# A change to a kernel

A Trainium2 kernel in raw Bass. Each change is traced through the code before it is run; then its result is given, and at the end why.

## The inputs

From the reference program:

~~~python
D_MODEL = 1024
BATCH = 1
SEQ = 1024
DEPTH = 2
DEC_BATCH = 1
DEC_SEQ = 32
PAST_LEN = 512
CHUNK = 64
N_A = DEPTH // 2
N_B = DEPTH - N_A
GLA_HEADS = 4
GLA_DK = D_MODEL // 2 // GLA_HEADS
GLA_DV = D_MODEL // GLA_HEADS
GLA_GATE_RANK = 16
GLA_TAU = 16.0
MLA_HEADS = 8
NOPE_DIM = 128
ROPE_DIM = 64
V_DIM = 128
Q_RANK = 512
KV_RANK = 256
ROPE_THETA = 10000.0
Q_BLOCK = 128
D_FF = 2816
CONV_W = 3
EPS = 1e-6
kernel_name = "yoco_gla_mla_convglu_stream_step"
_drawn_inputs = setup_inputs
def setup_inputs(seed: int = 0) -> dict:
    key = jax.random.key(seed)
    ks = iter(jax.random.split(key, 40))
    def nrm(shape, scale=1.0):
        return scale * jax.random.normal(next(ks), shape, jnp.float32)
    def gain(shape):
        return 1.0 + nrm(shape, 0.02)
    dk, dv = GLA_HEADS * GLA_DK, GLA_HEADS * GLA_DV
    return {
        "x_prompt": nrm((BATCH, SEQ, D_MODEL)),
        "x_sample": nrm((DEC_BATCH, DEC_SEQ, D_MODEL)),
        "state_gla": nrm((N_A, DEC_BATCH, GLA_HEADS, GLA_DK, GLA_DV)),
        "state_ffn_conv": nrm((DEPTH, DEC_BATCH, CONV_W - 1, D_FF)),
        "cache_mla_ckv": nrm((DEC_BATCH, PAST_LEN, KV_RANK)),
        "cache_mla_kpe": nrm((DEC_BATCH, PAST_LEN, ROPE_DIM)),
        "norm_mix": gain((DEPTH, D_MODEL)),
        "norm_ffn": gain((DEPTH, D_MODEL)),
        "w_ffn_in": nrm((DEPTH, D_MODEL, 2 * D_FF), D_MODEL ** -0.5),
        "ffn_conv_w": nrm((DEPTH, CONV_W, D_FF), CONV_W ** -0.5),
        "ffn_conv_b": nrm((DEPTH, D_FF), 0.02),
        "w_ffn_out": nrm((DEPTH, D_FF, D_MODEL), 0.5 * D_FF ** -0.5),
        "w_gla_in": nrm((N_A, D_MODEL, 2 * dk + 2 * dv), D_MODEL ** -0.5),
        "w_gla_a1": nrm((N_A, D_MODEL, GLA_GATE_RANK), D_MODEL ** -0.5),
        "w_gla_a2": nrm((N_A, GLA_GATE_RANK, dk), GLA_GATE_RANK ** -0.5),
        "b_gla_a": nrm((N_A, dk), 0.1),
        "gla_out_norm": gain((N_A, GLA_DV)),
        "w_gla_out": nrm((N_A, dv, D_MODEL), 0.5 * dv ** -0.5),
        "w_mla_dq": nrm((N_B, D_MODEL, Q_RANK), D_MODEL ** -0.5),
        "mla_q_norm": gain((N_B, Q_RANK)),
        "w_mla_uq": nrm((N_B, Q_RANK, MLA_HEADS * (NOPE_DIM + ROPE_DIM)), Q_RANK ** -0.5),
        "mla_qn_norm": gain((N_B, NOPE_DIM)),
        "mla_qp_norm": gain((N_B, ROPE_DIM)),
        "w_mla_out": nrm((N_B, MLA_HEADS * V_DIM, D_MODEL), 0.5 * (MLA_HEADS * V_DIM) ** -0.5),
        "kv_stream_norm": gain((D_MODEL,)),
        "w_mla_dkv": nrm((D_MODEL, KV_RANK + ROPE_DIM), D_MODEL ** -0.5),
        "mla_kv_norm": gain((KV_RANK,)),
        "w_mla_ukv": nrm((KV_RANK, MLA_HEADS * (NOPE_DIM + V_DIM)), KV_RANK ** -0.5),
        "mla_kn_norm": gain((NOPE_DIM,)),
        "mla_kp_norm": gain((ROPE_DIM,)),
    }
def setup_inputs(seed=0):
    import zlib
    import numpy as np
    out = dict(_drawn_inputs(seed))
    spreads = {}
    factors = {'cache_mla_kpe': 3.42,
     'ffn_conv_b': 6.778,
     'gla_out_norm': 8.0,
     'mla_q_norm': 8.0,
     'mla_qn_norm': 8.0,
     'mla_qp_norm': 30.233,
     'kv_stream_norm': 2.774,
     'mla_kv_norm': 3.056,
     'mla_kn_norm': 8.0,
     'mla_kp_norm': 9.134}
    for name, (base, spread) in spreads.items():
        noise = np.random.default_rng([zlib.crc32(name.encode()), seed]).standard_normal(out[name].shape)
        drawn = base * np.exp(spread * noise) if base else spread * noise
        out[name] = __import__('jax').numpy.asarray(drawn.astype(out[name].dtype))
    for name, factor in factors.items():
        out[name] = (out[name] * factor).astype(out[name].dtype)
    return out
~~~

## The kernel

This version passes the check below. Parts that the changes do not touch are left out, as marked.

~~~python
from contextlib import ExitStack
import numpy as np
import concourse.bass as bass
from concourse import mybir
F32 = mybir.dt.float32
F32R = mybir.dt.float32r
U32 = mybir.dt.uint32
ALU = mybir.AluOpType
ACT = mybir.ActivationFunctionType
AX = mybir.AxisListType
P = 128
D = 1024
KD = D // P
SEQ, DEC, PAST = 1024, 32, 512
T = SEQ + DEC
TC = T // 3
NCH = T // TC
EPS = 1e-6
GH, DK, DV, GRANK = 4, 128, 256, 16
GRP = 128
NG = SEQ // GRP
LEVELS = (64, 32, 16, 8, 4, 2, 1)
TAU = 16.0
MH, NOPE, ROPE, QR, KVR = 8, 128, 64, 512, 256
NKEY = SEQ + PAST + DEC
# ... lines 26 to 33 left out
ND = 8
# ... lines 35 to 38 left out
TH = T // 2
# ... lines 40 to 43 left out
TOK = [(t * P, P) for t in range(NG)] + [(SEQ, DEC)]
# ... lines 45 to 48 left out
def constants():
# ... lines 50 to 53 left out
        half, first, r = ROPE // 2, m // ROPE * ROPE, m % ROPE
        c[first + (r + half) % ROPE, 2 * P + m] = -1.0 if r < half else 1.0
        c[first:first + ROPE, 3 * P + m] = 1.0
    masks = np.zeros((P, len(LEVELS) * 64), np.uint32)
    for n, h in enumerate(LEVELS):
        for j in range(P):
            for col in range(64):
                masks[j, n * 64 + col] = j // (2 * h) == col // h and j % (2 * h) < h
    pos = np.concatenate([np.arange(SEQ), PAST + np.arange(DEC)]).astype(np.float32)
    half = ROPE // 2
    inv = np.float32(10000.0) ** (-np.arange(half, dtype=np.float32) * np.float32(2.0) / np.float32(ROPE))
    ang = (pos[None, :] * inv[:, None]).astype(np.float32)
    table = np.concatenate([np.tile(np.cos(ang), (4, 1)), np.tile(np.sin(ang), (4, 1))], axis=1)
    return c, masks, table.astype(np.float32)
def build(nc, A, O):
    ctx = ExitStack()
    with ctx:
        base = (nc.sbuf_base + 31) // 32 * 32
        def at(name, shape, col, dt=F32):
            return nc.alloc_sbuf_tensor_at(name, shape, dt, offset=base + 4 * col)
        xT = at("xT", [P, KD, T], 0)
# ... lines 75 to 80 stand in the diff
        wraw = [at(f"wraw{s}", [P, WC], W + (2 + s) * WC) for s in range(2)]
        wlo = [at(f"wlo{s}", [P, WC], W + (2 + s) * WC, F32R) for s in range(2)]
        R = W + 4 * WC
        SM = R + 18272
        ident = at("ident", [P, P], SM)
        ones = at("ones", [P, P], SM + P)
        rot = at("rot", [P, P], SM + 2 * P)
        masks = at("masks", [P, 7 * 64], SM + 3 * P, U32)
        par = at("par", [P, 4, P], SM + 3 * P + 448)
        epsc = at("epsc", [P, 1], SM + 7 * P + 448)
        ebl = at("ebl", [P, NG + 1], SM + 7 * P + 448 + 8)
        mx = at("mx", [P, 2], SM + 7 * P + 448 + 24)
        nb = at("nb", [P, 2], SM + 7 * P + 448 + 32)
        ls = at("ls", [P, 2], SM + 7 * P + 448 + 40)
        rl = at("rl", [P, 2], SM + 7 * P + 448 + 48)
        scrap = at("scrap", [P, 2], SM + 7 * P + 448 + 56)
        csv = at("csv", [P, 2, 88], SM - 176)
        nr = at("nr", [P, T], SM - 176 - T)
        bones = at("bones", [P, P], SM + 3 * P)
        SQ_AT = {1: (R + 10752, R + 10752 + 6 * TC), 2: (R, R + 6 * TC), 3: (R, R + 16008)}
        sq_of = {n: (at(f"sqr{n}", [P, 6, TC], a), at(f"sqt{n}", [P, 4, TC], b)) for n, (a, b) in SQ_AT.items()}
        def sq_row(n, row):
            return sq_of[n][0][:, row, :] if row < 6 else sq_of[n][1][:, row - 6, :]
        xs = at("xs", [P, 9, D], R)
        prow = at("prow", [P, 4, P], R + 9 * D)
        sq0a = at("sq0a", [P, KD // 2, TC], W)
        sq0b = at("sq0b", [P, KD // 2, TC], R + 9 * D + 12 * P)
        pmix = at("pmix", [2 * KD, P], R + 9 * D + 12 * P + KD * TC)
        a1raw = at("a1raw", [P, KD * GRANK], R + 8 * T + 19 * DV + 4 * T)
        a1lo = at("a1lo", [P, KD * GRANK], R + 8 * T + 19 * DV + 4 * T, F32R)
        a1hi = at("a1hi", [P, KD * GRANK], R + 8 * T + 19 * DV + 4 * T + KD * GRANK, F32R)
        A1 = (a1hi, a1raw, a1lo)
        gq = at("gq", [P, 2, T], R)
        gahi = at("gahi", [P, 2, T], R, F32R)
        gqd = at("gqd", [P, T], R + 2 * T)
        ge = at("ge", [P, T], R + 3 * T)
        gkd = at("gkd", [P, T], R + 4 * T)
        gsr = at("gsr", [P, 2, T], R + 3 * T)
        gP = at("gP", [P, T], R + 5 * T)
        gV = at("gV", [P, 9, DV], R + 6 * T)
        go = at("go", [P, 2, T], R + 6 * T + 9 * DV)
        galo = at("galo", [P, 2, T], R + 6 * T + 9 * DV, F32R)
        gkT = at("gkT", [P, 9, P], R + 6 * T + 9 * DV)
        gS0 = at("gS0", [P, DV], R + 8 * T + 9 * DV)
        gS = at("gS", [P, 9, DV], R + 8 * T + 10 * DV)
        gb = at("gb", [P, GH, T], R + 8 * T + 19 * DV)
        ZK = 5 * GRANK
        za = at("za", [ZK, GH * DK], R + 9 * D + 4 * P)
        zah = at("zah", [ZK, GH * DK], R + 9 * D + 8 * P, F32R)
        zs = at("zs", [ZK, T], R + 6 * T, F32R)
        zab = [at(f"zab{h}", [P, T], R + n * T) for h, n in enumerate((3, 2, 5, 4))]
        zcm = at("zcm", [P, T], R + 6 * T + 9 * DV)
        fg = [at(f"fg{i}", [P, T + 8], 6144 + i * (T + 8)) for i in range(2)]
        fc = at("fc", [P, T], R + 16896)
        sm = [at(f"sm{i}", [P, 2 + DEC], R + 16896 + T + i * (DEC + 8)) for i in range(2)]
        HB = HK * TH
        hflat = at("hflat", [P, 2 * KD * TH + KD * TH], R + HB)
        T_AT = {"T3": (R, R + HB), "T4": (R + 7 * HB, R + 2 * HB),
                "T1": (R + 6 * HB, R + 3 * HB), "T2": (R + 5 * HB, R + 4 * HB)}
        t_hi = {n: at(f"{n}hi", [P, HK, TH], a, F32R) for n, (a, _) in T_AT.items()}
        t_lo = {n: at(f"{n}lo", [P, HK, TH], b, F32R) for n, (_, b) in T_AT.items()}
        t_raw = {n: hflat[:, b - R - HB:b - R].rearrange("p (k t) -> p k t", k=HK) for n, (_, b) in T_AT.items()}
        EXTRA = ("S2", "S3", "S4")
        s_raw = [at(f"s_raw{i}", [P, 3 * QB], (1 - i) * 3072) for i in range(2)]
        s_lo = [at(f"s_lo{i}", [P, 3 * QB], (1 - i) * 3072, F32R) for i in range(2)]
        s_hi = [at(f"s_hi{i}", [P, 3 * QB], (1 - i) * 3072 + 3 * QB, F32R) for i in range(2)]
        fcr = at("fcr", [P, 2 * QB], R + 16896, F32R)
        GA_AT = [T_AT[n] for n in ("T2", "T2", "T1")]
        fahi = [at(f"fahi{i}", [P, 2, T], GA_AT[i][0], F32R) for i in range(NG2)]
        falo = [at(f"falo{i}", [P, 2, T], GA_AT[i][1], F32R) for i in range(NG2)]
# ... lines 151 to 165 left out
        cqh = at("cqh", [P, 4, T], H, F32R)
        cql = at("cql", [P, 4, T], H + 4 * T, F32R)
        cqs = at("cqs", [P, 4, T], H + 4 * T)
        HL = H + 8 * T
# ... lines 170 to 192 left out
        K_AT, KL_AT = (W + 2048 - NKEY, H), (W + 4096, H + NKEY)
        Q_AT = (R + 2 * NKEY + KT * P, H + 2 * NKEY)
        V_AT = (R + 2 * NKEY, H + 2 * NKEY + 2 * T)
        P_AT = (R + 2 * NKEY + KT * P + 2 * T, H + 2 * NKEY + 2 * T + KT * P)
# ... lines 197 to 207 left out
        AT = H + 2 * NKEY + 4 * T + KT * P
# ... lines 209 to 216 left out
        ys = at("ys", [P, 9, D], H)
        css = at("css", [88, 2, P], H + 9 * D)
        ps = ctx.enter_context(nc.psum_tensor("ps", [P, 8, 512], F32))
# ... lines 220 to 229 left out
        def S(name):
            name = SECOND[name][0] if name in SECOND else name
            if name not in sems:
                sems[name] = ctx.enter_context(nc.semaphore(name))
            return sems[name]
# ... lines 235 to 279 left out
        A_BANKS, B_BANKS, C_BANKS = (0, 1, 2), (3, 4, 5), (6, 7)
# ... lines 281 to 284 left out
        PIECES = [(0, 0, TC, 0), (1, 0, TC, TC), (2, 0, SEQ - 2 * TC, 2 * TC), (2, SEQ - 2 * TC, DEC, SEQ + 2)]
# ... lines 286 to 300 left out
        def norm_add_pool(pool, n, j, k):
# ... lines 302 to 308 left out
            pool.tensor_tensor(total, sq_row(n, ring_row(q, 0)) if k == 1 else total, sq_row(n, ring_row(q, k)),
                               ALU.add).then_inc(S("sq_added"), 1)
# ... lines 311 to 388 left out
        def norm_lo_dve(dve, m, j, ks=range(POOL_LO, KD)):
            for k in ks:
                dve.wait_ge(S("h_hi"), KD * (NCH * m + j) + k + 1)
                dve.tensor_tensor(like_raw(hl[:, k, tc(j)], m, j), raw_row(m, j, k),
                                  like_raw(hh[:, k, tc(j)].bitcast(F32), m, j), ALU.subtract).then_inc(S("h_lo_dve"), 1)
# ... lines 394 to 398 left out
        def down_norm_dve(dve, before, n, m, row, banks, after=None, first=0):
# ... lines 400 to 409 left out
        def norm_hi_act(act, m, j, k):
            act.wait_ge(S("h32"), KD * (NCH * m + j) + k + 1)
            act.activation(like_raw(hh[:, k, tc(j)], m, j), raw_row(m, j, k), ACT.Copy).then_inc(S("h_hi"), 1)
# ... lines 413 to 416 left out
        def norm_lo_pool(pool, m, j, k):
            pool.wait_ge(S("h_hi"), KD * (NCH * m + j) + k + 1)
            pool.tensor_tensor(like_raw(hl[:, k, tc(j)], m, j), raw_row(m, j, k),
                               like_raw(hh[:, k, tc(j)].bitcast(F32), m, j), ALU.subtract).then_inc(S("h_lo"), 1)
# ... lines 421 to 445 left out
        def down_pe(pe, c, before, a_hi, a_lo, bufs=None, ready=None, banks=C_BANKS,
                    after=None, by_chunk=True):
# ... lines 448 to 463 left out
        def down_add(dve, before, i, j, m, banks):
            dve.wait_ge(S("down_mm"), before + i + 1)
            dve.tensor_tensor(xT[:, m, tc(j)], xT[:, m, tc(j)], ps[:, banks[i % len(banks)], 0:TC], ALU.add)\
               .then_inc(S("down_added"), 1)
        def down_dve(dve, before, banks=C_BANKS, by_chunk=True):
# ... lines 469 to 490 left out
        hhf = at("hhf", [P, KD * T], H, F32R)
        hf32 = at("hf32", [P, KD * T], H)
# ... lines 493 to 506 left out
        def xblock(name):
# ... lines 508 to 511 left out
            return hh[:, rows, cols], h32[:, rows, cols], hl[:, rows, cols]
        def side(n, f):
# ... lines 514 to 516 left out
            if n == "S4":
                at_ = (2 * (f % 2) + 1) * T + TH
                return hh[:, 2 * (f % 2), cols], hf32[:, at_:at_ + QB], hh[:, 2 * (f % 2) + 1, cols]
            r_ = 0 if n == "S2" else 2
            return hl[:, r_, cols], h32[:, r_ + 1, cols], hl[:, r_ + 1, cols]
# ... lines 522 to 585 left out
        def sp_block(sp, layer, name, part):
# ... lines 587 to 593 left out
            else:
                odd = name == "X11"
                sp.wait_ge(S(f"a_stored{int(odd)}"), nth(f"a_stored{int(odd)}", 16 * (NFG * layer + 4 * part + 4 + (not odd))))
                first, t0 = ND * part + (1 if odd else 2), TH if name == "X22" else 0
                src = A["s_a"][first:first + ND - 1:2, :, t0:t0 + TH].rearrange("q p t -> p q t")
# ... lines 599 to 694 left out
        def pe_ffn_start(pe, c, n, m, b0):
            wv = w_views(c[0], 0, KD, 2 * P)
            pe.wait_ge(S("w_lo"), c[1] + 1)
            for j in range(NCH):
                for part, banks in enumerate((A_BANKS, B_BANKS)):
                    if part == 1 and j == 0:
                        pe.wait_ge(S("down_added"), 2 + 24 * b0)
                    for k in range(KD):
                        if part == 0:
                            row_ready(pe, m, j, k)
                        last = mm3(ps[:, banks[j], 0:TC], [v[:, k, part * P:(part + 1) * P] for v in wv],
                                   (hh[:, k, tc(j)], hl[:, k, tc(j)]), k == 0, k == KD - 1)
# ... lines 707 to 720 left out
        def pe_unit_ffn(pe, layer, c, f):
# ... lines 722 to 726 left out
            def x_part(k0, t0):
                return [lambda k, s, v=v: v[:, k0 + k, t0 + s * HH:t0 + (s + 1) * HH] for v in (hh, hl)]
# ... lines 729 to 846 left out
        def pe_down_ffn(pe, layer, c, before, g, after=None, banks=C_BANKS):
# ... lines 848 to 861 left out
        def act_ffn(act, layer, c0, m):
# ... lines 863 to 877 left out
            def gate_first():
# ... lines 879 to 881 left out
                for j in range(NCH):
                    act.activation(fg[0][:, 2 + j * TC:2 + (j + 1) * TC], ps[:, A_BANKS[j], 0:TC], ACT.Copy)
                act.activation(sm[0][:, 2:2 + DEC], ps[:, A_BANKS[2], TC - DEC:TC], ACT.Copy).then_inc(S("gate_taken"), 1)
# ... lines 885 to 988 left out
        def dve_ffn(dve, layer, c0, b0, m):
            cv = par[:, 1 + layer, :]
            def s_sums(f):
# ... lines 992 to 1008 left out
                dve.tensor_tensor(w[2], w[2], w[3], ALU.add).then_inc(S("s_sum"), 1)
# ... lines 1010 to 1064 left out
            def gate_left(f):
# ... lines 1066 to 1070 left out
                dve.tensor_tensor(v, two_of(first_left) if f == 2 else v, two(U_DOWN), ALU.add).then_inc(S("summed"), 1)
            def up_right(f):
                left, right = [two_of(a_rows(f)[:, n, :]) for n in range(2)]
                dve.wait_ge(S("snap"), cnt("snap", layer, f, 3))
                dve.tensor_tensor(right, left, two(U_SIDE), ALU.add).then_inc(S("summed"), 1)
            def up_left(f):
# ... lines 1077 to 1079 left out
                dve.tensor_tensor(left, left, two(U_DOWN), ALU.add).then_inc(S("summed"), 1)
            def gate_right(f):
                v = two_of(fg[f % 2][:, 2 + TH:2 + T])
                if f == 1:
                    dve.wait_ge(S("snap"), cnt("snap", layer, f, 2))
                    dve.wait_ge(S("prod"), cnt("prod", layer, f, ORDER(f).index("P5") + 1))
                    dve.tensor_tensor(v, v, two(U_EARLY), ALU.add).then_inc(S("conv_step"), 1)
# ... lines 1087 to 1089 left out
                dve.tensor_tensor(v, v, two(U_SIDE), ALU.add).then_inc(S("summed"), 1)
            def STEPS(f):
                return 3 * (NF * layer + f) + layer + 1
            def conv(f, between=None):
                g, s_ = fg[f % 2], sm[f % 2]
                steps = STEPS(f)
                if f:
                    dve.wait_ge(S("summed"), cnt("summed", layer, f, 4))
                    dve.tensor_copy(s_[:, 2:2 + DEC], g[:, 2 + SEQ:2 + T])
# ... lines 1099 to 1101 left out
                dve.tensor_scalar(fc[:, :], g[:, 2:2 + T], cv[:, f + 2 * NF:f + 2 * NF + 1],
                                  cv[:, f + 3 * NF:f + 3 * NF + 1], ALU.mult, ALU.add).then_inc(S("conv_step"), 1)
                dve.wait_ge(S("conv_step"), steps + 1)
                dve.scalar_tensor_tensor(fc[:, 0:SEQ], g[:, 1:1 + SEQ], cv[:, f + NF:f + NF + 1], fc[:, 0:SEQ],
                                         ALU.mult, ALU.add).then_inc(S("conv_step"), 1)
                dve.scalar_tensor_tensor(fc[:, SEQ:T], s_[:, 1:1 + DEC], cv[:, f + NF:f + NF + 1], fc[:, SEQ:T],
                                         ALU.mult, ALU.add).then_inc(S("conv_step"), 1)
# ... lines 1109 to 1114 left out
                dve.scalar_tensor_tensor(fc[:, 0:SEQ], g[:, 0:SEQ], cv[:, f:f + 1], fc[:, 0:SEQ], ALU.mult, ALU.add)
                dve.wait_ge(S("conv_step"), steps + 3)
                dve.scalar_tensor_tensor(fc[:, SEQ:T], s_[:, 0:DEC], cv[:, f:f + 1], fc[:, SEQ:T],
                                         ALU.mult, ALU.add).then_inc(S("conv"), 1)
# ... lines 1119 to 1135 left out
            def into_x(f, n):
# ... lines 1137 to 1144 left out
                for m, half, bank in places:
                    row = two_of(xT[:, PAIRS[p][m], half * TH:(half + 1) * TH])
                    last = dve.tensor_tensor(row, row, two(bank), ALU.add)
                last.then_inc(S("summed"), 1)
            def first_add(i):
# ... lines 1150 to 1153 left out
                dve.tensor_tensor(xT[:, m, tc(j)], xT[:, m, tc(j)], ps[:, FIRST_BANKS[i % 6], 0:TC], ALU.add)\
# ... lines 1155 to 1334 left out
        def level_cols(hl_):
            return T if 2 * hl_ <= DEC else SEQ
# ... lines 1337 to 1350 left out
        def pe_gla_t(pe, j):
            wv = views((a1hi, a1lo), 0, KD, GRANK)
            for k in range(KD):
                row_ready(pe, 0, j, k)
                last = mm3(ps[0:GRANK, B_BANKS[j], 0:TC], [v[:, k, :] for v in wv],
                           (hh[:, k, tc(j)], hl[:, k, tc(j)]), k == 0, k == KD - 1)
            last.then_inc(S("t_mm"), 1)
        def pe_gla_z(pe, j, heads):
            pe.wait_ge(S("t_sb"), 2 * (j + 1))
            for h in heads:
                z_bank_free(pe, j, h)
                pe.matmul(ps[:, Z_BANKS[j][h], 0:TC], zah[:, h * DK:(h + 1) * DK], zs[:, tc(j)],
                          start=True, stop=True).then_inc(S("z_mm"), 1)
        def pe_gla_qk(pe, c, i, j):
            wv = w_views(c[0], 0, KD, 2 * DK)
            for k in range(KD):
                last = mm3(ps[:, (A_BANKS, B_BANKS)[i][j], 0:TC], [v[:, k, i * DK:(i + 1) * DK] for v in wv],
                           (hh[:, k, tc(j)], hl[:, k, tc(j)]), k == 0, k == KD - 1)
            last.then_inc(S("qk_mm"), 1)
        def pe_gla_head(pe, h, banks, after=None):
            def v_unit(t):
                if t == 0:
                    pe.wait_ge(S("w_lo"), gc(h, 1)[1] + 1)
# ... lines 1374 to 1383 stand in the diff
                    nc.tensor.matmul(out, xl_, wv_[0][:, k, :], start=False, stop=False)
                    last_ = nc.tensor.matmul(out, xh_, wv_[1][:, k, :], start=False, stop=(k == KD - 1))
                last_.then_inc(S("v_mm"), 1)
            def level(n_):
                hl_ = LEVELS[n_]
                pe.wait_ge(S("lvl_qk"), h * 7 + n_ + 1)
                pe.wait_ge(S("lvl_P"), h * 9 + n_ + 2)
                for g in range(NG):
                    rhs = gqd[:, g * GRP:(g + 1) * GRP].rearrange("p (b u t) -> p b u t", u=2, t=hl_)[:, :, 1, :]
                    out_ = ps[:, C_BANKS[0], g * 64:(g + 1) * 64].rearrange("p (b t) -> p b t", t=hl_)
                    last_ = pe.matmul(out_, gkd[:, g * GRP:(g + 1) * GRP], rhs, start=True, stop=True)
                if 2 * hl_ <= DEC:
                    rhs = gqd[:, SEQ:T].rearrange("p (b u t) -> p b u t", u=2, t=hl_)[:, :, 1, :]
                    out_ = ps[0:DEC, C_BANKS[1], 0:DEC // 2].rearrange("p (b t) -> p b t", t=hl_)
                    last_ = pe.matmul(out_, gkd[:, SEQ:T], rhs, start=True, stop=True)
                last_.then_inc(S("lvl_mm"), 1)
            v_unit(0)
            pe.wait_ge(S("qk_sb"), h * 6 + 6)
            pe.wait_ge(S("z_min"), NCH * GH)
            pe.wait_ge(S("down_added"), h * 24 + 2)
            for g in range(NG):
                cols = slice(g * GRP, (g + 1) * GRP)
                last = pe.matmul(ps[:, C_BANKS[g // 4], (g % 4) * P:(g % 4 + 1) * P],
                                 gq[:, 1, cols], gq[:, 0, cols], start=True, stop=True)
            last.then_inc(S("diag_mm"), 1)
            v_unit(1)
            pe.wait_ge(S("lvl_P"), h * 9 + 1)
            pe.matmul(ps[0:DEC, C_BANKS[0], 0:DEC], gq[:, 1, SEQ:T], gq[:, 0, SEQ:T],
                      start=True, stop=True).then_inc(S("diag_mm"), 1)
            for n_ in range(len(LEVELS)):
                level(n_)
                v_unit(2 + n_)
            def r_unit(i, j, between=None):
                wv_ = w_views(gc(h, 2)[0], 0, KD, DV)
# ... lines 1418 to 1424 stand in the diff
                    last_ = mm3(ps[:, A_BANKS[j], 0:TC], [v[:, k, i * P:(i + 1) * P] for v in wv_],
                                (hh[:, k, tc(j)], hl[:, k, tc(j)]), k == 0, k == KD - 1)
                    if k == KD - 1:
                        last_.then_inc(S("r_mm"), 1)
                    if between is not None:
                        between(k)
            r_unit(0, 0)
            r_unit(0, 1)
            pe.wait_ge(S("kdec"), h + 1)
            pe.wait_ge(S("lvl_P"), h * 9 + 9)
            for g, (t0, n) in enumerate(TOK):
                last = pe.transpose(ps[0:n, KT_BANKS[g // 4], (g % 4) * P:(g % 4 + 1) * P],
# ... lines 1437 to 1443 stand in the diff
                if g >= 2:
                    pe.wait_ge(S("state"), h * 9 + g - 1)
                pe.matmul(ps[:, STATE_BANKS[g % 2], 0:DV], gkT[0:n, g, :], gV[0:n, g, :], start=True, stop=True)\
                  .then_inc(S("state_mm"), 1)
            state_step(0)
            state_step(1)
            r_unit(0, 2, lambda k: state_step(k + 2) if k + 2 <= NG else None)
            pe.wait_ge(S("qb"), h + 1)
            for r_ in range(6):
                vt, part = r_ // 3, r_ % 3
                if r_ >= 2:
                    pe.wait_ge(S("o_sb"), h * 6 + r_ - 1)
                groups = (range(0, 4), range(4, 8), range(8, 9))[part]
                for g in groups:
                    t0, n = TOK[g]
                    out = ps[:, C_BANKS[r_ % 2], (g % 4) * P:(g % 4) * P + n]
                    vc = slice(vt * P, (vt + 1) * P)
                    last = pe.matmul(out, gV[0:n, g, vc], gP[0:n, t0:t0 + n], start=True, stop=(g == 0))
                    if g > 0:
                        if r_ < 3:
                            pe.wait_ge(S("state"), h * 9 + g)
                        s0 = gS0[:, vc] if g == NG else gS[:, g - 1, vc]
                        last = pe.matmul(out, s0, gqd[:, t0:t0 + n], start=False, stop=True)
# ... lines 1467 to 1518 left out
        def act_gla_qk(act, n, i, j):
            act.wait_ge(S("qk_mm"), n)
            act.activation(gq[:, i, tc(j)], ps[:, (A_BANKS, B_BANKS)[i][j], 0:TC], ACT.Copy,
# ... lines 1522 to 1529 left out
        def act_gla_start(act):
            def t_copy(j):
                act.wait_ge(S("t_mm"), j + 1)
                if j == 0:
                    act.wait_ge(S("z_mask"), 1)
# ... lines 1535 to 1572 left out
            for h in range(GH):
                z_abs(2, h)
            z_soft(2, 0)
            act_gla_qk(act, 6, 1, 2)
            for h in range(1, GH):
                z_soft(2, h)
            act_gla_decays(act, 0, 0)
        def act_gla_head(act, h, final=False):
            act.dma_start(gS0[:, :], A["state_gla"][0, 0, bass.ds(h, 1)].rearrange("h d v -> d (h v)"))\
               .then_inc(S("s0_loaded"), 16)
            def v_copy(t):
                act.wait_ge(S("v_mm"), h * 9 + t + 1)
                n = TOK[t][1]
                act.activation(gV[0:n, t, :], ps[0:n, A_BANKS[t % 3], 0:DV], ACT.Copy)\
                   .then_inc(S("v_sb"), 1)
            v_copy(0)
            v_copy(1)
            for n_ in range(1, len(LEVELS)):
                act_gla_decays(act, h, n_)
                v_copy(n_ + 1)
                if n_ == 2:
# ... lines 1594 to 1600 stand in the diff
            act.activation(ebl[:, 0:NG], bh[:, 0:SEQ].rearrange("p (g t) -> p g t", t=GRP)[:, :, GRP - 1],
                           ACT.Exp, scale=1.0 / TAU)
            act.activation(ebl[:, NG:NG + 1], bh[:, T - 1:T], ACT.Exp, scale=1.0 / TAU).then_inc(S("end_b"), 1)
            def silu(i, j):
                act.wait_ge(S("r_mm"), h * 6 + 3 * i + j + 1)
                act.activation(gsr[:, i, tc(j)], ps[:, A_BANKS[j], 0:TC], ACT.Silu).then_inc(S("r_silu"), 1)
            for i, (g0, ng, n) in enumerate(((0, 4, P), (4, 4, P), (8, 1, DEC))):
                act.wait_ge(S("kT_mm"), h * 3 + i + 1)
                act.activation(gkT[0:n, g0:g0 + ng, :],
                               ps[0:n, KT_BANKS[i], 0:ng * P].rearrange("p (g d) -> p g d", d=P),
                               ACT.Copy).then_inc(S("kT_sb"), 1)
            silu(0, 0)
            silu(0, 1)
            act_split(act, gc(h, 3), WC)
            silu(0, 2)
            act.wait_ge(S("state"), h * 9 + 9)
            for out, g in ((O["gla_prompt"], NG - 1), (O["gla_sample"], NG)):
                act.dma_start(out[0, 0, bass.ds(h, 1)].rearrange("h d v -> d (h v)"), gS[:, g, :])\
                   .then_inc(S("state_out"), 16)
            for r_ in range(6):
                vt, part = r_ // 3, r_ % 3
                t0, n = ((0, 512), (512, 512), (SEQ, DEC))[part]
                act.wait_ge(S("o_mm"), h * 6 + r_ + 1)
                act.activation(go[:, vt, t0:t0 + n], ps[:, C_BANKS[r_ % 2], 0:n], ACT.Copy)\
                   .then_inc(S("o_sb"), 1)
                act.wait_ge(S("o_sb"), h * 6 + r_ + 1)
                act.activation(gq[:, vt, t0:t0 + n], go[:, vt, t0:t0 + n], ACT.Square).then_inc(S("o_sq"), 1)
            log_exp_table(act)
            for j in range(NCH):
                act.wait_ge(S("o_sum_mm"), h * NCH + j + 1)
                act.activation(gq[:, 0, tc(j)], ps[:, B_BANKS[j], 0:TC], ACT.Ln, bias=epsc[:, 0:1],
                               scale=1.0 / DV).then_inc(S("o_ln"), 1)
# ... lines 1633 to 1667 left out
        def dve_gla_head(dve, h, final, between=None):
# ... lines 1669 to 1689 left out
            def lvl_P(n_):
# ... lines 1691 to 1694 left out
                if 2 * hl_ <= DEC:
                    dve.copy_predicated(
                        gP[0:DEC, SEQ:T].rearrange("p (b u t) -> p b u t", u=2, t=hl_)[:, :, 1, :],
                        m[0:DEC, 0:DEC // 2].rearrange("p (b t) -> p b t", t=hl_),
                        ps[0:DEC, C_BANKS[1], 0:DEC // 2].rearrange("p (b t) -> p b t", t=hl_))
                dve.copy_predicated(
                    gP[:, 0:SEQ].rearrange("p (b u t) -> p b u t", u=2, t=hl_)[:, :, 1, :]
                    .rearrange("p (g b) t -> p g b t", g=NG),
                    m.rearrange("p (o b t) -> p o b t", o=1, t=hl_).broadcast_to([P, NG, 64 // hl_, hl_]),
                    ps[:, C_BANKS[0], :].rearrange("p (g b t) -> p g b t", g=NG, t=hl_))\
# ... lines 1705 to 1709 left out
                last = dve.tensor_tensor(v, ps[:, C_BANKS[i], :].rearrange("p (g t) -> p g t", t=P),
                                         ident[:, :].rearrange("p (o t) -> p o t", o=1).broadcast_to([P, 4, P]),
                                         ALU.mult)
            last.then_inc(S("lvl_P"), 1)
            lvl_e(1)
            dve.wait_ge(S("diag_mm"), h * 2 + 2)
            dve.tensor_tensor(gP[0:DEC, SEQ:T], ps[0:DEC, C_BANKS[0], 0:DEC], ident[0:DEC, 0:DEC], ALU.mult)\
               .then_inc(S("lvl_P"), 1)
            dve.wait_ge(S("lvl_P"), h * 9 + 2)
            for n_ in range(len(LEVELS)):
                lvl_P(n_)
                if n_ + 1 < len(LEVELS):
                    lvl_qk(n_ + 1)
                if n_ + 2 < len(LEVELS):
                    lvl_e(n_ + 2)
                if between is not None:
                    between(n_)
            dve.wait_ge(S("lvl_qk"), h * 7 + 7)
            for v, b, n in ((ge[:, 0:SEQ], bh[:, 0:SEQ], GRP), (ge[:, SEQ:T], bh[:, SEQ:T], DEC)):
                v, b = v.rearrange("p (g t) -> p g t", t=n), b.rearrange("p (g t) -> p g t", t=n)
                last = dve.tensor_tensor(v, b[:, :, n - 1:n].broadcast_to(list(v.shape)), b, ALU.subtract)
# ... lines 1731 to 1736 stand in the diff
            dve.wait_ge(S("s0_loaded"), h * 16 + 16)
            dve.wait_ge(S("state_out"), h * 32 + 16)
            for g in range(NG + 1):
                dve.wait_ge(S("state_mm"), h * 9 + g + 1)
                src = ps[:, STATE_BANKS[g % 2], 0:DV]
                if g == 0:
                    dve.tensor_copy(gS[:, 0, :], src).then_inc(S("state"), 1)
                else:
                    dve.wait_ge(S("state"), h * 9 + g)
                    old = gS0[:, :] if g == NG else gS[:, g - 1, :]
                    dve.scalar_tensor_tensor(gS[:, g, :], old, ebl[:, g:g + 1], src, ALU.mult, ALU.add)\
                       .then_inc(S("state"), 1)
            for j in range(NCH):
                dve.wait_ge(S("o_root"), h * NCH + j + 1)
                for i in range(2):
                    last = dve.scalar_tensor_tensor(go[:, i, tc(j)], go[:, i, tc(j)],
                                                    par[:, 0, R_GON + i:R_GON + i + 1],
                                                    gq[:, 0, tc(j)], ALU.mult, ALU.mult)
                last.then_inc(S("o_normed"), 1)
            for j in range(NCH):
                dve.wait_ge(S("o_normed"), h * NCH + j + 1)
# ... lines 1758 to 1771 left out
        def dve_gla(dve):
# ... lines 1773 to 1776 left out
            def z_min(j, h):
                dve.wait_ge(S("z_abs"), GH * j + h + 1)
                dve.tensor_scalar(gb[:, h, tc(j)], ps[:, Z_BANKS[j][h], 0:TC],
                                  par[:, 0, R_BA + h:R_BA + h + 1], 0.0, ALU.add, ALU.min).then_inc(S("z_min"), 1)
# ... lines 1781 to 1785 left out
            def z_scan(j, h):
                u = GH * j + h
                dve.wait_ge(S("z_log"), u + 1)
                dve.wait_ge(S("z_mask"), 4)
                dve.tensor_tensor_scan(gb[:, h, scan_cols(j)], zcm[:, scan_cols(j)], gb[:, h, scan_cols(j)], 0.0,
                                       ALU.mult, ALU.add).then_inc(S("z_scan"), 1)
# ... lines 1792 to 1830 left out
        def pool_gla_head(pool, h, final=False):
            split_parts(pool, gc(h, 2), range(8), 8)
            pool_split(pool, gc(h, 3), WC)
            for j in range(NCH):
                pool.wait_ge(S("o_sq"), h * 6 + 4 + j)
                pool.tensor_tensor(gq[:, 0, tc(j)], gq[:, 0, tc(j)], gq[:, 1, tc(j)], ALU.add).then_inc(S("o_pair"), 1)
            for j in range(NCH):
                pool.wait_ge(S("ga_hi"), h * NCH + j + 1)
                pool.tensor_tensor(galo[:, 0, tc(j)], go[:, 0, tc(j)], gahi[:, 0, tc(j)].bitcast(F32),
                                   ALU.subtract).then_inc(S("ga_lo"), 1)
            if not final:
                pool_split(pool, gc(h, 4), WC)
        def pool_gla(pool):
            def x_pairs(j):
                for i in range(KD // 2):
                    pool.wait_ge(S("sq0"), KD * j + 2 * i + 2)
                    pool.tensor_tensor(x_square(2 * i), x_square(2 * i), x_square(2 * i + 1), ALU.add)\
                        .then_inc(S("sq0_pair"), 1)
            x_pairs(0)
            pool_split(pool, chunk(0), KD * GRANK, A1)
            pool_split(pool, gc(0, 0), WC)
            norm_out_pool(pool, 0, [0])
            pool.wait_ge(S("x_mm"), 2 * (NG + 1))
            pool.memset(zs[:, :].bitcast(F32), 0.0).then_inc(S("z_mask"), 1)
            x_pairs(2)
            pool.wait_ge(S("par_mm"), 2)
            pool.memset(zcm[:, :], 1.0).then_inc(S("z_mask"), 1)
            pool.wait_ge(S("z_mask"), 2)
            pool.memset(zcm[:, 0:SEQ].rearrange("p (g t) -> p g t", t=GRP)[:, :, 0:1], 0.0).then_inc(S("z_mask"), 1)
            pool.memset(zcm[:, SEQ:SEQ + 1], 0.0).then_inc(S("z_mask"), 1)
            norm_out_pool(pool, 0, [1, 2])
            pool_split(pool, gc(0, 1), WC)
            with pool.Fori(0, GH - 1) as h:
                pool_gla_head(pool, h)
                pool_split(pool, gc(h, 5), WC)
            pool_gla_head(pool, GH - 1, True)
        def sp_gla_qk(sp, h):
            c = gc(h, 0)
            v = w3(c[0], KD, 2 * DK)
            sp_load(sp, c, [(v[:, :, 0:DK], w_gla[:, :, bass.ds(h * DK, DK)]),
                            (v[:, :, DK:2 * DK], w_gla[:, :, bass.ds(h * DK + QK, DK)])])
        def sp_gla_v(sp, h):
            c = gc(h, 1)
            sp_load(sp, c, halves(w3(c[0], KD, DV), w_gla[:, :, bass.ds(h * DV + 2 * QK, DV)]))
        def sp_gla_rd(sp, h):
            sp.wait_ge(S("qk_mm"), h * 6 + 6)
            c = gc(h, 2)
            sp_load(sp, c, halves(w3(c[0], KD, DV), w_gla[:, :, bass.ds(h * DV + (2 * QK + GH * DV), DV)]))
            sp.wait_ge(S("v_mm"), h * 9 + 9)
            c = gc(h, 3)
            sp_load(sp, c, halves(w3(c[0], 2, D), w_gout[:, bass.ds(h * 2, 2), :]))
        MLA_N = (KVR, P, 2 * P, 2 * P)
        MLA_ROW = (R_KVS, R_KVS, R_MIX + KD, R_MIX + KD)
        def scale_dve(dve, i, ks=range(KD)):
            slot, _, loads, _ = chunk(C_MLA + i)
# ... lines 1886 to 2001 left out
        def pe_unit(pe, i):
# ... lines 2003 to 2019 left out
            elif kind == "v":
                wv = kv_view(slot)
                for t in range(2 * j, min(2 * j + 2, KT)):
                    m = min(P, NKEY - t * P)
                    out = ps[0:m, bank, (t % 2) * 2 * P:(t % 2 + 1) * 2 * P]
                    for k in range(2):
                        xh_, xl_ = chi[:, k, t * P:t * P + m], clo[:, k, t * P:t * P + m]
                        nc.tensor.matmul(out, xh_, wv[0][:, k, 2 * P:4 * P], start=(k == 0), stop=False)
                        nc.tensor.matmul(out, xl_, wv[0][:, k, 2 * P:4 * P], start=False, stop=False)
                        last = nc.tensor.matmul(out, xh_, wv[1][:, k, 2 * P:4 * P], start=False, stop=(k == 1))
# ... lines 2030 to 2096 left out
        def dve_unit(dve, i):
# ... lines 2098 to 2108 left out
            elif kind == "v":
# ... lines 2110 to 2115 left out
                else:
                    last = dve.tensor_copy(vst[0:DEC, :, 12:13, :], src[0:DEC, :, 0:1, :])
                last.then_inc(S("unit_dve"), 1)
            elif kind == "r":
# ... lines 2120 to 2127 left out
                dve.tensor_tensor(v, v, arp[:, :], ALU.add).then_inc(S("rope_sum"), 1)
# ... lines 2129 to 2145 left out
        def load_v(sp, h):
# ... lines 2147 to 2149 left out
            sp.dma_start(av[h % 2][0:DEC, KT - 1, :], A["s_v"][h][0:DEC, n:n + P])\
# ... lines 2151 to 2155 left out
        def sp_prep(sp, p):
# ... lines 2157 to 2174 left out
            def v_out():
                wait_taken(sp, (p, "v", 0, 6))
                for hp in range(2):
                    sp.dma_start(A["s_v"][2 * p + hp][:, 0:(KT - 1) * P], vst[:, hp, 0:KT - 1, :].rearrange("p t v -> p (t v)"))\
                      .then_inc(S("v_left"), 16)
                    sp.dma_start(A["s_v"][2 * p + hp][0:DEC, (KT - 1) * P:KT * P], vst[0:DEC, hp, KT - 1, :])\
# ... lines 2181 to 2216 left out
        ATT = [(t * P, P, 0, P * (t + 1)) for t in range(NG)] + [(SEQ, DEC, SEQ, PAST + DEC)]
# ... lines 2218 to 2374 left out
        def act_att(act):
# ... lines 2376 to 2378 left out
            for s in range(NS + 2):
# ... lines 2380 to 2389 left out
                if 1 <= s <= NS:
                    t = STEPS[s - 1][1]
                    m = ATT[t][1]
                    for r_ in range(ROUNDS[s - 1]):
# ... lines 2394 to 2399 left out
                        if t == NG and r_ == ROUNDS[s - 1] - 1:
                            nt -= 1
                            act.activation(buf[0:DEC, i0 + nt, 0:m], ps[0:DEC, bank, nt * P:nt * P + m], ACT.Copy)
# ... lines 2403 to 2431 left out
        def dve_att(dve):
            def add(s, place):
# ... lines 2434 to 2437 left out
            for s in range(NS + 2):
                if s < NS:
# ... lines 2440 to 2444 left out
                    if t < NG:
                        dve.memset(flat[0:64, c0 + nk - 64:c0 + nk], MASKED).then_inc(S("masked"), 1)
                        dve.wait_ge(S("masked"), sum(t_ < NG for _, t_ in STEPS[:s + 1]))
# ... lines 2448 to 2450 left out
                add(s, 0)
# ... lines 2452 to 2458 left out
                early = s < NS and STEPS[s][1] == NG
                if early:
                    add(s, 1)
# ... lines 2462 to 2469 left out
                if not early:
                    add(s, 1)
# ... lines 2472 to 2498 left out
        SWAPS = [(0, 512), (512, 512), (SEQ, DEC)]
        OUT_AT = {(2, 0): (0, 1), (2, 1): (2, 3), (2, 2): (4, 5), (3, 0): (6, 7), (3, 1): (8,)}
        def pe_mla(pe):
            pe.wait_ge(S("w_lo"), C_MLA + 1)
            wv = w_views(C_MLA % 2, 0, KD, KVR)
            for j in range(NCH):
                for i in range(2):
                    for k in range(KD):
                        if i == 0:
                            row_ready(pe, 2, j, k)
                        last = mm3(ps[:, (A_BANKS, B_BANKS)[i][j], 0:TC], [v[:, k, i * P:(i + 1) * P] for v in wv],
                                   (hh[:, k, tc(j)], hl[:, k, tc(j)]), k == 0, k == KD - 1)
# ... lines 2511 to 2517 left out
            for j in range(NCH):
                for k in range(KD):
                    last = mm3(ps[:, A_BANKS[j], 0:TC], [v[:, k, :] for v in wv],
                               (hh[:, k, tc(j)], hl[:, k, tc(j)]), k == 0, k == KD - 1)
# ... lines 2522 to 2529 left out
            for r_ in range(3):
                if r_ == 2:
                    pe.wait_ge(S("kpe_sb"), 1)
                for t in range(4):
# ... lines 2534 to 2536 left out
                    else:
                        last = pe.transpose(ps[:, A_BANKS[0], t * P:(t + 1) * P], kst[:, t, :], ident[:, :])
                last.then_inc(S("cache_mm"), 1)
            def kpe_sums():
# ... lines 2541 to 2543 left out
                for j in range(NCH):
                    last_ = pe.matmul(ps[:, A_BANKS[j], 0:TC], ones[0:ROPE, :], kq[0:ROPE, tc(j)], start=True, stop=True)
                last_.then_inc(S("kpe_mm"), 1)
            def swap(part):
# ... lines 2548 to 2553 left out
                t0, n = SWAPS[part]
                pe.matmul(ps[:, C_BANKS[part % 2], 0:n], rot[:, :], kpe[:, t0:t0 + n], start=True, stop=True)\
                  .then_inc(S("kpe_mm"), 1)
            def out_turn(t):
                t0, n = TOK[t]
# ... lines 2559 to 2564 left out
                for i_ in range(2):
                    pe.transpose(ps[0:n, bank, i_ * P:(i_ + 1) * P], cqr[:, 2 + i_, t0:t0 + n], ident[:, :])
                pe.transpose(ps[0:n, bank, KVR:CP], kpe[0:ROPE, t0:t0 + n], ident[0:ROPE, 0:ROPE]).then_inc(S("out_mm"), 1)
            for i in range(4):
# ... lines 2569 to 2578 left out
                for j in range(NCH):
                    for k in range(KD):
                        last = mm3(ps[:, (B_BANKS, A_BANKS)[i % 2][j], 0:TC],
                                   [v[:, k, (i % 2) * P:(i % 2 + 1) * P] for v in wv],
                                   (hh[:, k, tc(j)], hl[:, k, tc(j)]), k == 0, k == KD - 1)
# ... lines 2584 to 2609 left out
        def act_mla(act):
            split_scaled_act(act, 1)
            for i in range(2):
                act.wait_ge(S("ckv_mm"), i + 1)
                for j in range(NCH):
                    bank = (A_BANKS, B_BANKS)[i][j]
# ... lines 2616 to 2621 left out
            for j in range(NCH):
                last = act.activation(kpe[:, tc(j)], ps[:, A_BANKS[j], 0:TC], ACT.Copy)
# ... lines 2624 to 2634 left out
            act.activation(kph[:, SEQ:SEQ + PAST], ps[:, A_BANKS[0], 0:PAST], ACT.Copy)
            act.activation(khl[0:ROPE, SEQ:SEQ + PAST], ps[0:ROPE, A_BANKS[0], 0:PAST], ACT.Copy)\
# ... lines 2637 to 2642 left out
            for j in range(NCH):
                last = act.activation(kq[:, tc(j)], ps[:, A_BANKS[j], 0:TC], ACT.Ln,
# ... lines 2645 to 2654 left out
            def cq_copy(i):
# ... lines 2656 to 2659 left out
                for j in range(NCH):
                    last = act.activation(cqr[:, i, tc(j)], ps[:, (B_BANKS, A_BANKS)[i % 2][j], 0:TC], ACT.Copy)
# ... lines 2662 to 2670 left out
            for t, (t0, n) in enumerate(TOK):
# ... lines 2672 to 2720 left out
        def dve_mla(dve):
            for i in (1, 2):
                scale_dve(dve, i)
            for r_ in range(3):
                dve.wait_ge(S("latent_hi"), r_ + 1)
                cached = slice(SEQ, SEQ + PAST)
                src, hi, lo = (ps[:, C_BANKS[r_], 0:PAST], chi[:, r_, cached], clo[:, r_, cached]) if r_ < 2 else \
                    (ps[ROPE:P, A_BANKS[0], 0:PAST], kph[ROPE:P, cached], khl[ROPE:P, cached])
# ... lines 2729 to 2738 left out
            for part, (t0, n) in enumerate(SWAPS):
                dve.wait_ge(S("kpe_mm"), part + 3)
                dve.tensor_tensor(kq[:, t0:t0 + n], ps[:, C_BANKS[part % 2], 0:n],
                                  cos[:, 1, t0:t0 + n], ALU.mult).then_inc(S("kpe_done"), 1)
            dve.tensor_tensor(kpe[:, :], kpe[:, :], cos[:, 0, :], ALU.mult).then_inc(S("kpe_done"), 1)
            dve.wait_ge(S("kpe_done"), 5)
            dve.tensor_tensor(kpe[:, :], kpe[:, :], kq[:, :], ALU.add).then_inc(S("kpe_done"), 1)
# ... lines 2746 to 2786 left out
        def pool_mla(pool):
# ... lines 2788 to 2799 left out
            for j in range(NCH):
                for i in (0, 2):
                    pool.wait_ge(S("cq_sq"), i // 2 + 1)
                    pool.wait_ge(S("cq_sq_dve"), i // 2 + 1)
                    pool.tensor_tensor(cqs[:, i, tc(j)], cqs[:, i, tc(j)], cqs[:, i + 1, tc(j)], ALU.add)\
# ... lines 2805 to 2810 left out
        def sp_mla(sp):
# ... lines 2812 to 2836 left out
            sp.dma_start(O["ckv_sample"][0], ost[2][0:DEC, 2, 0:KVR]).then_inc(S("outs_left"), 16)
            sp.dma_start(O["kpe_sample"][0], ost[2][0:DEC, 2, KVR:CP]).then_inc(S("outs_left"), 16)
# ... lines 2839 to 2848 left out
        def x_last():
            t0, n = TOK[NG]
            return xT[:, :, t0:t0 + n], ps[:, 2, 0:KD * n].rearrange("p (k t) -> p k t", t=n)
        def x_tile(t, half):
            t0, n = TOK[t]
            return (xT[:, 4 * half:4 * half + 4, t0:t0 + n],
# ... lines 2855 to 2863 left out
        def y_pe(pe, u):
            t, half, _, _ = Y_UNITS[u]
            t0, n = TOK[t]
# ... lines 2867 to 2871 left out
            for i in range(4):
                last = pe.transpose(ps[0:n, u % 6, i * P:(i + 1) * P], xT[:, 4 * half + i, t0:t0 + n], ident[:, :])
# ... lines 2874 to 2888 left out
        def _(sp):
            def x_load(tiles):
                for t in tiles:
                    t0, n = TOK[t]
                    src = A["x_prompt"][0, t0:t0 + n, :] if t < NG else A["x_sample"][0]
# ... lines 2894 to 2938 left out
            def y_left(units):
                for t, half, name, count in units:
                    t0, n = TOK[t]
                    cols = slice(half * 512, (half + 1) * 512)
                    sp.wait_ge(S(name), count)
                    dst = O["y_prompt"][0, t0:t0 + n, cols] if t < NG else O["y_sample"][0, :, cols]
# ... lines 2945 to 2993 left out
        def _(dve):
# ... lines 2995 to 3008 left out
            x_copies(range(6, NG))
            dve.wait_ge(S("x_mm"), 2 * (NG + 1))
# ... lines 3011 to 3019 left out
        def _(pe):
            pe.wait_ge(S("consts"), 32)
            def x_turn(t):
                t0, n = TOK[t]
                if t % 3 == 0:
                    pe.wait_ge(S(f"x_loaded{t // 3}"), 3 * 16)
                for half in range(2):
                    if 2 <= t < NG:
                        pe.wait_ge(S("x_turned"), 2 * t + half - 3)
                    for i in range(4):
                        k = 4 * half + i
                        out = ps[:, 4 + (2 * t + half) % 4, i * n:(i + 1) * n] if t < NG else ps[:, 2, k * n:(k + 1) * n]
# ... lines 3032 to 3056 left out
OUTPUTS = [("y_prompt", (1, SEQ, D)), ("y_sample", (1, DEC, D)), ("gla_prompt", (1, 1, GH, DK, DV)),
           ("ffn_prompt", (2, 1, 2, FF)), ("ckv_prompt", (1, SEQ, KVR)), ("kpe_prompt", (1, SEQ, ROPE)),
           ("gla_sample", (1, 1, GH, DK, DV)), ("ffn_sample", (2, 1, 2, FF)),
           ("ckv_sample", (1, DEC, KVR)), ("kpe_sample", (1, DEC, ROPE))]
# ... lines 3061 to 3078 left out
~~~

## The check

Each version is built for the chip and then run in the instruction-level simulator with its race detector on. The run must end, and the outputs must be finite and agree with the reference within bounds. A version can fail by a data race, a semaphore race, a deadlock, NaN or inf, wrong values, a read of memory that it has not written, or a refusal by the build. The simulator fills memory that was never written with NaN and refuses most reads of bytes that still belong to an earlier tile.

## Change 1, to the kernel above

~~~diff
--- before.py
+++ after.py
@@ -75,6 +75,7 @@
         H = KD * T
         hh = at("hh", [P, KD, T], H, F32R)
         hl = at("hl", [P, KD, T], H + KD * T, F32R)
+        hhl = at("hhl", [P, 2, KD, T], H, F32R)
         h32 = at("h32", [P, KD, T], H + KD * T)
         W = H + 2 * KD * T
         whi = [at(f"whi{s}", [P, WC], W + s * WC, F32R) for s in range(2)]
@@ -1374,10 +1375,21 @@
                     pe.wait_ge(S("qk_sb"), h * 6 + 5)
                     pe.wait_ge(S("z_min"), 2 * GH)
                 if t >= 3:
-                    pe.wait_ge(S("v_sb"), h * 9 + t - 2)
+                    pe.wait_ge(S("v_sb"), h * 10 + t - 2)
                 t0, n = TOK[t]
                 wv_ = w_views(gc(h, 1)[0], 0, KD, DV)
                 out = ps[0:n, A_BANKS[t % 3], 0:DV]
+                if t == NG:
+                    both = ps[0:2 * n, A_BANKS[t % 3], 0:DV]
+                    for k in range(KD):
+                        xh_, xhl_ = hh[:, k, t0:t0 + n], hhl[:, :, k, t0:t0 + n]
+                        if k:
+                            nc.tensor.matmul(out, xh_, wv_[1][:, k, :], start=False, stop=False)
+                        last_ = nc.tensor.matmul(both, xhl_, wv_[0][:, k, :], start=(k == 0), stop=(k == KD - 1))
+                        if k == 0:
+                            nc.tensor.matmul(out, xh_, wv_[1][:, k, :], start=False, stop=False)
+                    last_.then_inc(S("v_mm"), 1)
+                    return
                 for k in range(KD):
                     xh_, xl_ = hh[:, k, t0:t0 + n], hl[:, k, t0:t0 + n]
                     nc.tensor.matmul(out, xh_, wv_[0][:, k, :], start=(k == 0), stop=False)
@@ -1418,7 +1430,7 @@
                 if (i, j) == (0, 0):
                     pe.wait_ge(S("w_lo"), gc(h, 2)[1] + 1)
                 if i == 0:
-                    pe.wait_ge(S("v_sb"), h * 9 + 7 + j)
+                    pe.wait_ge(S("v_sb"), h * 10 + (7, 8, 10)[j])
                 else:
                     pe.wait_ge(S("r_silu"), h * 6 + j + 1)
                 for k in range(KD):
@@ -1437,7 +1449,7 @@
                                     ge[:, t0:t0 + n], ident[:, :])
                 if g in (3, 7, 8):
                     last.then_inc(S("kT_mm"), 1)
-            pe.wait_ge(S("v_sb"), h * 9 + 9)
+            pe.wait_ge(S("v_sb"), h * 10 + 10)
             def state_step(g):
                 n = TOK[g][1]
                 pe.wait_ge(S("kT_sb"), h * 3 + (1 if g < 4 else 2 if g < 8 else 3))
@@ -1594,7 +1606,8 @@
                     act_split(act, gc(h, 2), WC)
             act.wait_ge(S("end_e"), h + 1)
             act.activation(ge[:, :], ge[:, :], ACT.Exp, scale=1.0 / TAU).then_inc(S("end_exp"), 1)
-            v_copy(8)
+            act.wait_ge(S("v_mm"), h * 9 + 9)
+            act.activation(gV[0:DEC, NG, :], ps[DEC:2 * DEC, A_BANKS[NG % 3], 0:DV], ACT.Copy).then_inc(S("v_sb"), 1)
             act.wait_ge(S("lvl_mm"), h * 7 + 7)
             bh = gb[:, bass.ds(h, 1), :].rearrange("p h t -> p (h t)")
             act.activation(gqd[:, :], bh, ACT.Exp, scale=1.0 / TAU).then_inc(S("b_exp"), 1)
@@ -1731,6 +1744,9 @@
             last.then_inc(S("end_e"), 1)
             dve.wait_ge(S("end_exp"), h + 1)
             dve.tensor_tensor(ge[:, :], ge[:, :], gq[:, 1, :], ALU.mult).then_inc(S("kdec"), 1)
+            dve.wait_ge(S("v_sb"), h * 10 + 9)
+            dve.tensor_tensor(gV[0:DEC, NG, :], ps[0:DEC, A_BANKS[NG % 3], 0:DV], gV[0:DEC, NG, :],
+                              ALU.add).then_inc(S("v_sb"), 1)
             dve.wait_ge(S("b_exp"), h + 1)
             dve.tensor_tensor(gqd[:, :], gqd[:, :], gq[:, 0, :], ALU.mult).then_inc(S("qb"), 1)
             dve.wait_ge(S("end_b"), h + 1)
~~~

### Trace

1. Hunks in order.
 a. `hhl` is a new F32R name [P, 2, KD, T] at word H, over the bytes of `hh` and `hl`.
 b. `v_unit`: the `v_sb` threshold becomes h*10+t-2, and t = 8 gets a path with 64-row matmuls into bank A_BANKS[2] = 2.
 c. `r_unit`: thresholds become h*10 + 7, 8, 10.
 d. The wait before `state_step` becomes h*10+10.
 e. ACT: `v_copy(8)` becomes a wait on `v_mm` and a copy of PSUM rows 32:64 into `gV[0:32, 8, :]`, incrementing `v_sb`.
 f. DVE: after `kdec`, a wait on `v_sb` h*10+9, then an add of PSUM rows 0:32 into `gV[0:32, 8, :]`, incrementing `v_sb`.

2. Does `hhl` cover the right bytes? H = 8*1056 = 8448 words. `hh` is at H and `hl` at H + KD*T, so index 1 of `hhl` steps 8448 words and lands exactly on `hl`. The end is H + 16896 = W, which is where `whi` begins, so nothing grows. `hhl[:, s, k, t]` is `hh[:, k, t]` for s = 0 and `hl[:, k, t]` for s = 1. The step of 8448 elements fits the 16-bit step field of which the Trainium skill's SBUF page speaks, and the pattern stays inside the partition row.

3. Who writes those bytes? `norm_hi_act` writes `hh` through F32R and `norm_lo_pool` or `norm_lo_dve` writes `hl` through F32R. The columns 1024:1056 lie in chunk j = 2. The old t = 8 path read the same columns of `hh` and `hl` at the same point of the PE queue, and `pe_gla_t` had already waited with `row_ready(pe, 0, j, k)` for each row it multiplied. The bytes are therefore ready, and their values are F32R roundings. Nothing is written under the name `hhl`, but these are fixed-address aliases, such as `h32` over `hl`.

4. Operand shapes. For k = 0, `xhl_` is [128, 2, 32], so 64 stationary columns; the moving operand `wv_[0][:, k, :]` is [128, 256]; `both` is `ps[0:64, 2, 0:256]`. This is 256 fp32 columns, half a bank, at start partition 0. The order of the stationary columns puts xh in rows 0 to 31 and xl in rows 32 to 63. Could the builder refuse a stationary operand with two free dimensions? Dim 0 is the partition and the rest are element steps, the form that the SBUF page allows. No printed line imposes a flat stationary operand. It remains a small unknown.

5. Accumulation. At k = 0 the start matmul covers rows 0:64, so it clears the bits of bank 2 over quadrants 0 and 1 and overwrites. Then `out` = rows 0:32 adds xh·W_lo. For k = 1 to 7, `out` adds xh·W_lo first, and then `both` adds xh·W_hi to rows 0:32 and xl·W_hi to rows 32:64. Both quadrants carry set bits from the first matmul. The PSUM page's rule that a start clears every quadrant it touches is met here, since only one start occurs. Is a stop lost? `stop=(k == KD - 1)` sits on the last `both`, which covers `out` as well. Matmuls complete in program order, so `last_` marks all of them.

6. Result. Rows 0:32 hold xh·W_hi + xh·W_lo and rows 32:64 hold xl·W_hi. Copy plus add gives the three products that the old path accumulated. Only the order of rounding differs, which is of no weight against the bounds.

7. Count of `v_sb` per head. ACT: `v_copy(0)`, `v_copy(1)`, then n_ = 1..6 gives `v_copy(2)` to `v_copy(7)`: 8. The new copy is the 9th and the DVE add the 10th. Ten per head matches h*10: the bases are 0, 10, 20, 30. `v_mm` still rises by 9, because the new path increments once and returns, so `h * 9 + 9` on SP and ACT stays right.

8. Bank recycling. t = 3 waits for 10h+1, which is v 0 copied out of bank 0. t = 5 waits for 10h+3, v 2 out of bank 2. t = 8 waits for 10h+6, v 5 out of bank 2. r_unit j = 0 needs v 6 out of bank 0: count 7. j = 1 needs v 7 out of bank 1: count 8. j = 2 needs both readers of bank 2 finished: count 10. Each threshold names the right event.

9. Two engines now increment `v_sb`. Can a wait be met by different increments? DVE waits for 10h+9 before the add, so the 10th follows the 9th. ACT's first increment of the next head waits for `v_mm` of that head, and PE issues that matmul only after its wait for 10h+10. So the 10th precedes the next head's first, and the increments are totally ordered.

10. ACT copy. It reads PSUM at start partition 32, 32 partitions, and writes SBUF start partition 0. Both are quadrant starts with 32 rows. ScalarE may read PSUM and write SBUF; the Trainium skill states no rule that input and output of an activation must begin in the same quadrant. The wait on `v_mm` comes first. Old readers of `gV[:, 8, :]` on PE are the last head's state and output matmuls, which stand before this `v_mm` in PE order. That closes the write after read.

11. DVE add. One PSUM input, `ps[0:32, 2, 0:256]`, and one SBUF input, `gV[0:32, 8, :]`; the PSUM page allows at most one tensor input from PSUM. Output and SBUF input are the same access, element for element. The read after ACT's write is closed by the wait for 10h+9, which also carries ACT's `v_mm` wait. The DVE neighbours touch `ge`, `gq` and `gqd`, not `gV`, and each side keeps its own wait.

12. Is there a collision on bank 2? ACT's read and DVE's read are ordered. PE's next write to bank 2 is r_unit(0, 2), after 10h+10. Now PE's transposes wait for `kdec` and `lvl_P`, which DVE increments before the add: could `KT_BANKS` contain bank 2? Its line is left out. In the passing version `v_copy(8)` came after `end_exp`, and `kdec` depended on `end_exp` alone, so a transpose into bank 2 would already have been unordered with that copy. The passing code thus implies that the transposes avoid bank 2. `STATE_BANKS` is used only after the wait for 10.

13. Deadlock? ACT needs `v_mm` 9h+9, from PE's `v_unit(8)` after `level(6)`, which needs `lvl_P` and `lvl_qk`; DVE issues these before `end_e`. `v_unit(8)` needs only `v_copy(5)`. DVE's new wait needs ACT's 9th, which stands right after `end_exp`. PE reaches the wait for 10 after the transposes; r_unit(0, 0) and (0, 1) need only 7 and 8. DVE's add needs nothing that PE does after that wait. ACT's `kT_sb` copies need transposes, which need `kdec`, already past. No cycle.

14. Total of `v_sb` rises from 36 to 40. `SECOND` lets a later name share a semaphore, and its table is left out; a constant base of 36 over `v_sb` would matter. No printed line shows one, so the verdict does not rest on it.

15. Weighing. No fault follows from the printed lines. The riskiest new access is DVE's read of PSUM bank 2 and `gV` after ACT's copy, closed by `dve.wait_ge(S("v_sb"), h * 10 + 9)` in front and by r_unit's threshold of 10 behind. Left over are the unseen semaphore table and the two-dimensional stationary operand. The forecast is a pass.

Verdict before the run: it passes the check (chance of passing: 85 in 100).

### Result

The version was refused by the build.

~~~text
AssertionError: matmul: the stationary operand (lhsT) lowers to [[16896, 128], [8448, 2], [1, 32]], which must be a [K, M] pattern with exactly one free dimension (got 3 dims including the partition dim); slice or rearrange lhsT so its free dims merge (the compiler back end: "RHS AP can only have one free dimension")
  line 3062, in _: pe_gla(pe)
  line 1523, in pe_gla: pe_gla_head(pe, h, GLA_DOWN)
  line 1427, in pe_gla_head: v_unit(2 + n_)
  line 1388, in v_unit: last_ = nc.tensor.matmul(both, xhl_, wv_[0][:, k, :], start=(k == 0), stop=(k == KD - 1))
~~~

## Trying a fix

The build refuses the stationary operand of the 64-row matmul in `v_unit(8)`: `hhl[:, :, k, t0:t0 + n]` lowers to [8448, 2], [1, 32] after the partition dimension. Since `hh` and `hl` lie KD*T = 8448 words apart, these two free dimensions cannot merge; the new `xhl_` line set the fault off, and no slice of `hhl` avoids it. A repair needs each row's 32 high and 32 low columns side by side, rounded to F32R and complete before PE reads them. Two 32-column matmuls would also build, but would give up the combined pass. The 512 words from R + 17536 end before `csv` at R + 18096. They cover `a1raw`, `a1hi` and part of `nr`, whose early uses precede `t_mm` 3. No other printed matmul uses `hhl`.

~~~diff
--- before.py
+++ after.py
@@ -76,5 +76,4 @@
         hh = at("hh", [P, KD, T], H, F32R)
         hl = at("hl", [P, KD, T], H + KD * T, F32R)
-        hhl = at("hhl", [P, 2, KD, T], H, F32R)
         h32 = at("h32", [P, KD, T], H + KD * T)
         W = H + 2 * KD * T
@@ -112,4 +111,5 @@
         a1hi = at("a1hi", [P, KD * GRANK], R + 8 * T + 19 * DV + 4 * T + KD * GRANK, F32R)
         A1 = (a1hi, a1raw, a1lo)
+        hlast = at("hlast", [P, KD, 2 * DEC], R + 8 * T + 19 * DV + 4 * T, F32R)
         gq = at("gq", [P, 2, T], R)
         gahi = at("gahi", [P, 2, T], R, F32R)
@@ -1383,5 +1383,5 @@
                     both = ps[0:2 * n, A_BANKS[t % 3], 0:DV]
                     for k in range(KD):
-                        xh_, xhl_ = hh[:, k, t0:t0 + n], hhl[:, :, k, t0:t0 + n]
+                        xh_, xhl_ = hh[:, k, t0:t0 + n], hlast[:, k, :]
                         if k:
                             nc.tensor.matmul(out, xh_, wv_[1][:, k, :], start=False, stop=False)
@@ -1590,4 +1590,7 @@
                 z_soft(2, h)
             act_gla_decays(act, 0, 0)
+            act.wait_ge(S("t_mm"), NCH)
+            act.activation(hlast[:, :, 0:DEC], hh[:, :, SEQ:T].bitcast(F32), ACT.Copy)
+            act.activation(hlast[:, :, DEC:2 * DEC], h32[:, :, SEQ:T], ACT.Copy)
         def act_gla_head(act, h, final=False):
             act.dma_start(gS0[:, :], A["state_gla"][0, 0, bass.ds(h, 1)].rearrange("h d v -> d (h v)"))\
~~~

`hlast[:, k, :]` has one free dimension of 64 contiguous columns. ACT copies after `t_mm` 3, hence after the row writes and the reads of `a1hi` and `a1lo`. PE reads after a `v_sb` wait whose counted ACT copies follow both staging copies, so no semaphore is added. The buffer must last through head 3; the next `nr` values depend on that head's output. The main risk is a left-out use of these 512 words, followed by a second fault among the changed `v_sb` counts. A pass remains likely. Chance of passing: 80 in 100.

The patched version read memory that it had not written, or went out of bounds.

~~~text
RuntimeError: Attempt to read data for sbuf tensor h32_52 (id: 9) accessed memory that's potentially conflicting with
  - hl_51 (line 73, 
~~~

### A second try, on top of the first

The first fault is gone: the build now accepts the stationary operand, and the run reaches the staging. The first patch fell short in the name through which it reads. The message is cut after `hl_51 (line 73,`, but it says that a read through `h32` met bytes that belong to `hl`. Both names start at H + KD * T, and `h32` holds the rows before the split. Then `norm_lo_pool` and `norm_lo_dve` write the low parts over them through `hl`. The second staging copy of the first patch, `h32[:, :, SEQ:T]`, comes after those writes, so it reads under the earlier name. A repair has to read the same words through `hl`, their last writer, with an F32 view as the neighbouring copy has of `hh`. The wait on `t_mm` already supplies the order. The other staging copy reads `hh` under its own name, and PE reads `hlast` under the name that ACT writes.

~~~diff
--- before.py
+++ after.py
@@ -1592,5 +1592,5 @@
             act.wait_ge(S("t_mm"), NCH)
             act.activation(hlast[:, :, 0:DEC], hh[:, :, SEQ:T].bitcast(F32), ACT.Copy)
-            act.activation(hlast[:, :, DEC:2 * DEC], h32[:, :, SEQ:T], ACT.Copy)
+            act.activation(hlast[:, :, DEC:2 * DEC], hl[:, :, SEQ:T].bitcast(F32), ACT.Copy)
         def act_gla_head(act, h, final=False):
             act.dma_start(gS0[:, :], A["state_gla"][0, 0, bass.ds(h, 1)].rearrange("h d v -> d (h v)"))\
~~~

The copy reads the same words through `hl`, the name under which the low parts were written, so the ownership refusal should go. Bytes, shapes, counts and order stay as they were. What remains is what this stop may have hidden: a left-out user of the 512 staging words, or a fault in the 64-row accumulation or the `v_sb` counts of the change. The printed ranges and waits speak against each, so a pass is likely. Chance of passing: 84 in 100.

The patched version passed the check.

The run confirms the flat `hlast` operand, the read through `hl` and the changed `v_sb` counts together; the patched version was not run on a chip. It cures the fault and keeps the combined 64-row pass, at the cost of 512 words and two staging copies. That "early uses precede `t_mm` 3" holds for `nr`, and that its next values await head 3, were guesses at left-out lines; the pass proves neither. The try's list of overlaps is also incomplete: the 512 words lie under `fc` and `sm` of the feed-forward part as well, and that their uses come after head 3 rests on left-out lines too.

## Why change 1 failed

The deciding rule comes from the build's message: `lhsT` must lower to a [K, M] pattern with exactly one free dimension. Two free dimensions merge only if the outer step equals the inner count times the inner step, here 32 * 1 = 32, and the distance between `hh` and `hl` is far larger. Before the change, the t = 8 path handed matmul `hh[:, k, t0:t0 + n]` and `hl[:, k, t0:t0 + n]` one at a time, each with one free dimension.

The first try showed a second fault, brought in by its own patch: the simulator refuses a read through `h32` of bytes that were last written through `hl`, although both names are F32-sized views of the same words. Such a read has to use the name of the last writer, with `.bitcast(F32)` where the plain type is wanted. By the same rule, the change's own reads through `hhl`, a name under which nothing is written, would have been open to this refusal if the build had accepted the operand.

On a chip. The build refuses this version, so no program exists and nothing reaches a chip.

The trace in hindsight. Step 4 went wrong. It asked whether the builder could refuse two free dimensions, leaned on the SBUF page and on "No printed line imposes a flat stationary operand", and left the point as "a small unknown". That page's rule is about which dimension selects partitions, so it could not close the question. Step 2 already had the step of 8448 and step 4 the 32 tokens, which together show that the dimensions cannot merge. In the printed code the other stationary operands with a visible shape have one free dimension, such as `gkd[:, SEQ:T]`, while patterns with several free dimensions appear as moving operands or outputs, as in `level`. That was a hint, not a statement of the rule. Step 15 then kept the point as a leftover instead of the main risk. Step 3 was wrong to excuse reads through `hhl` because the names are fixed-address aliases: the first try's message shows that the simulator can refuse a read through one alias of bytes that were written through another. The recount of `v_sb` in step 7, ten per head, holds, and the patched version keeps it.

To carry over. When a change hands matmul a stationary slice that spans two indices, write its step and count pairs and check that the free dimensions merge into one (outer step equals inner count times inner step). Moving operands and outputs with several free dimensions do not show that `lhsT` may have them.
